# A change to a kernel

A Trainium2 kernel in Tile. Each change is traced through the code before it is run; then its result is given, and at the end why.

## The inputs

From the reference program:

~~~python
D_MODEL = 1024
BATCH = 1
SEQ = 512
DEPTH = 2
ROPE_BASE = 10000.0
NORM_EPS = 1e-6
MLA_HEADS = D_MODEL // 128
MLA_QK_NOPE = 128
MLA_QK_ROPE = 64
MLA_V_DIM = 128
MLA_Q_LORA = 3 * D_MODEL // 8
MLA_KV_LORA = D_MODEL // 8
ATTN_Q_BLOCK = 128
POOL_WINDOWS = (2, 4, 8, 16)
POOL_GROUPS = len(POOL_WINDOWS)
POOL_GROUP_DIM = D_MODEL // POOL_GROUPS
MIX_A = MLA_HEADS * MLA_V_DIM
MIX_B = POOL_GROUPS * POOL_GROUP_DIM
EVEN_MIX = MIX_A + MIX_B
EVEN_SPLITS = (MLA_Q_LORA, MLA_Q_LORA + MLA_KV_LORA, MLA_Q_LORA + MLA_KV_LORA + MLA_QK_ROPE,
               MLA_Q_LORA + MLA_KV_LORA + MLA_QK_ROPE + MIX_B)
EVEN_IN = EVEN_SPLITS[-1] + EVEN_MIX
RET_HEADS = D_MODEL // 256
RET_DK = 256
RET_DV = 512
RET_CHUNK = 128
RET_QK = RET_HEADS * RET_DK
RET_V = RET_HEADS * RET_DV
ODD_IN = 2 * RET_QK + 2 * RET_V
N_EVEN = (DEPTH + 1) // 2
N_ODD = DEPTH // 2
kernel_name = 'hybrid_mla_pool_retention_encoder'
_drawn_inputs = setup_inputs
def setup_inputs(seed: int = 0) -> dict:
    key = jax.random.key(seed)
    ks = jax.random.split(key, 24)
    f32 = jnp.float32
    nrm = lambda k, shape, scale: jax.random.normal(k, shape, f32) * scale
    gain = lambda k, shape: 1.0 + 0.05 * jax.random.normal(k, shape, f32)
    x = jax.random.normal(ks[0], (BATCH, SEQ, D_MODEL), f32)
    positions = (jnp.arange(SEQ, dtype=jnp.int32)[None, :]
                 + jax.random.randint(ks[1], (BATCH, 1), 0, 4096, dtype=jnp.int32))
    base_decay = jnp.log(2.0 ** (5.0 + jnp.arange(RET_HEADS, dtype=f32)) - 1.0)
    return {
        'x': x,
        'positions': positions,
        'a_norm_g': gain(ks[2], (N_EVEN, D_MODEL)),
        'a_w_in': nrm(ks[3], (N_EVEN, D_MODEL, EVEN_IN), D_MODEL ** -0.5),
        'a_q_norm_g': gain(ks[4], (N_EVEN, MLA_Q_LORA)),
        'a_w_uq': nrm(ks[5], (N_EVEN, MLA_Q_LORA, MLA_HEADS * (MLA_QK_NOPE + MLA_QK_ROPE)), MLA_Q_LORA ** -0.5),
        'a_kv_norm_g': gain(ks[6], (N_EVEN, MLA_KV_LORA)),
        'a_w_ukv': nrm(ks[7], (N_EVEN, MLA_KV_LORA, MLA_HEADS * (MLA_QK_NOPE + MLA_V_DIM)), MLA_KV_LORA ** -0.5),
        'a_pool_w': nrm(ks[8], (N_EVEN, POOL_GROUPS, POOL_GROUP_DIM, POOL_GROUP_DIM), POOL_GROUP_DIM ** -0.5),
        'a_pool_scale': 1.0 + 0.1 * jax.random.normal(ks[9], (N_EVEN, MIX_B), f32),
        'a_w_out': nrm(ks[10], (N_EVEN, EVEN_MIX, D_MODEL), EVEN_MIX ** -0.5),
        'r_norm_g': gain(ks[11], (N_ODD, D_MODEL)),
        'r_w_in': nrm(ks[12], (N_ODD, D_MODEL, ODD_IN), D_MODEL ** -0.5),
        'r_decay_fwd': base_decay[None, :] + 0.1 * jax.random.normal(ks[13], (N_ODD, RET_HEADS), f32),
        'r_decay_bwd': base_decay[None, :] + 0.1 * jax.random.normal(ks[14], (N_ODD, RET_HEADS), f32),
        'r_gn_g': gain(ks[15], (N_ODD, RET_V)),
        'r_w_out': nrm(ks[16], (N_ODD, RET_V, D_MODEL), RET_V ** -0.5),
        'final_norm_g': gain(ks[17], (D_MODEL,)),
    }
def setup_inputs(seed=0):
    import zlib
    import numpy as np
    out = dict(_drawn_inputs(seed))
    spreads = {}
    factors = {'a_q_norm_g': 8.0,
     'a_kv_norm_g': 8.0,
     'a_pool_scale': 5.135,
     'r_norm_g': 3.182,
     'r_gn_g': 6.355}
    for name, (base, spread) in spreads.items():
        noise = np.random.default_rng([zlib.crc32(name.encode()), seed]).standard_normal(out[name].shape)
        drawn = base * np.exp(spread * noise) if base else spread * noise
        out[name] = __import__('jax').numpy.asarray(drawn.astype(out[name].dtype))
    for name, factor in factors.items():
        out[name] = (out[name] * factor).astype(out[name].dtype)
    return out
~~~

## The kernel

This version passes the check below.

~~~python
import math
from contextlib import ExitStack
import numpy as np
import concourse.bass as bass
import concourse.tile as tile
from concourse import mybir
from concourse._compat import with_exitstack
from concourse.masks import make_identity
F32 = mybir.dt.float32
F32R = mybir.dt.float32r
I32 = mybir.dt.int32
I16 = mybir.dt.int16
AF = mybir.ActivationFunctionType
ALU = mybir.AluOpType
AX = mybir.AxisListType
P = 128
T = 512
DM = 1024
EPS = 1e-6
TWO_PI = 2.0 * math.pi
INV_2PI = 1.0 / TWO_PI
PIECES = (6.28125, 0.0019378662109375, -2.562999725341797e-06, 3.968374073792802e-09)
RND = 12582912.0
PI_LO = 3.1415925
WINDOWS = (2, 4, 8, 16)
PAD = 16
AN, QN, KVN, PSC, RN, GN = 0, 8, 11, 12, 20, 28
NVEC = 44
@with_exitstack
def trunk(ctx: ExitStack, tc: tile.TileContext, x, positions, a_norm_g, a_w_in, a_q_norm_g, a_w_uq,
          a_kv_norm_g, a_w_ukv, a_pool_w, a_pool_scale, a_w_out, r_norm_g, r_w_in, r_decay_fwd,
          r_decay_bwd, r_gn_g, r_w_out, final_norm_g, freqs, edges, x_turned, vectors, out):
    nc = tc.nc
    sb = ctx.enter_context(tc.tile_pool(name="sb", bufs=1))
    ps = ctx.enter_context(tc.tile_pool(name="ps", bufs=1, space=bass.MemoryType.PSUM))
    count = [0]
    BUFS = {"hT": 16, "xT": 8, "y": 8, "V": 8, "qk": 8, "pt": 8, "t": 9, "l1": 13,
            "raw": 4, "wH": 4, "wL": 3, "tw": 2, "x2": 2, "sm": 24}
    PBUFS = {"mm": 4, "sc": 2, "tr": 2}
    def S(tag, shape=(P, T), dt=F32):
        count[0] += 1
        return sb.tile(list(shape), dt, tag=tag, name=f"{tag}_{count[0]}", bufs=BUFS[tag])
    def C(name, shape, dt=F32):
        return sb.tile(list(shape), dt, tag=name, name=name, bufs=1)
    def PS(tag):
        count[0] += 1
        return ps.tile([P, T], F32, tag=tag, name=f"{tag}_{count[0]}", bufs=PBUFS[tag])
    mm = nc.tensor.matmul
    act = nc.scalar.activation
    V = nc.vector
    G = nc.gpsimd
    pin = tc.keep_in_program_order
    def f(ap):
        return ap.bitcast(F32)
    def mm3(pt, lH, lL, rH, rL, st, sp, pin=False):
        i = mm(pt, lhsT=lH, rhs=rH, start=st, stop=False)
        if pin:
            tc.keep_in_program_order(i)
        mm(pt, lhsT=lH, rhs=rL, start=False, stop=False)
        mm(pt, lhsT=lL, rhs=rH, start=False, stop=sp)
    cuts = [None, None]
    def split(src, tag):
        h = S(tag, dt=F32R)
        l = S(tag, dt=F32R)
        cuts[:] = nc.scalar.copy(h, src), V.tensor_sub(l, src, f(h))
        return h, l
    def wunit(src, *dims):
        return wsplit(*wload(src, *dims))
    def wload(src, *dims):
        n = int(np.prod(dims))
        names = "abc"[:len(dims)]
        pat = f"p ({' '.join(names)}) -> p {' '.join(names)}"
        kw = dict(zip(names, dims))
        raw = S("raw", (P, 1024))
        rv = raw[:, :n].rearrange(pat, **kw) if len(dims) > 1 else raw[:, :n]
        if isinstance(src, list):
            for i, one in enumerate(src):
                nc.sync.dma_start(rv[:, :, i], one)
        else:
            nc.sync.dma_start(rv, src)
        return raw, n, pat, kw, len(dims)
    def wsplit(raw, n, pat, kw, nd, cuts=1, then=lambda i: i):
        h = S("wH", (P, 1024), F32R)
        l = S("wL", (P, 1024), F32R)
        for i in range(cuts):
            c = slice(i * n // cuts, (i + 1) * n // cuts)
            then(nc.scalar.copy(h[:, c], raw[:, c]))
            then(V.tensor_sub(l[:, c], raw[:, c], f(h[:, c])))
        if nd > 1:
            return h[:, :n].rearrange(pat, **kw), l[:, :n].rearrange(pat, **kw)
        return h[:, :n], l[:, :n]
    mhalf = C("mhalf", (P, 8))[:, 0:4]
    cols = C("cols", (P, 48))[:, 0:NVEC]
    fq = C("fq", (P, 8))[:, 0:4]
    edge = C("edge", (P, 64))
    dec = C("dec", (P, 8))
    ssq = C("ssq", (P, 16))
    lg = C("lg", (P, 8))
    nlb = C("nlb", (P, 8))
    fsum = C("fsum", (P, 16))
    r2, nr2, r2s = [C(n, (P, 8))[:, 0:4] for n in ("r2", "nr2", "r2s")]
    C("fill", (P, 16))
    w_in = a_w_in[0]
    G.memset(mhalf, -0.5)
    nc.scalar.dma_start(cols, vectors)
    pin(nc.scalar.copy(fsum[:, 0:4], mhalf))
    xT = [S("xT") for _ in range(8)]
    xt = []
    def w_cols(w, c0):
        return wunit(w[:, c0:c0 + P].rearrange("(k p) n -> p k n", p=P), 8, P)
    raws = []
    def load_pair(q):
        raw = S("raw", (P, 1024))
        for i in range(2):
            k = 2 * q + i
            nc.sync.dma_start(xT[k], x_turned[k])
            nc.sync.dma_start(raw[:, i * 384:(i + 1) * 384], w_in[k * P:(k + 1) * P, 0:384])
        raws.append(raw)
    for q in range(3):
        load_pair(q)
    zero = S("t", dt=F32R)
    G.memset(f(zero), 0.0)
    warm = PS("sc")
    for i in range(8):
        mm(warm, lhsT=zero[:, 0:P], rhs=zero, start=True, stop=True)
    ident = C("ident", (P, P))
    make_identity(nc, ident)
    ones = C("ones", (P, P), F32R)
    G.memset(f(ones), 1.0)
    def col(i):
        return cols[:, i:i + 1]
    def pow_mhalf(sums, scale):
        v = S("sm", (P, 4))
        V.tensor_scalar(out=v, in0=sums, scalar1=scale, scalar2=EPS, op0=ALU.mult, op1=ALU.add)
        r = S("sm", (P, 4))
        G.tensor_tensor(out=r, in0=v, in1=mhalf, op=ALU.pow)
        return r
    def token_sums(sq):
        h, l = split(sq, "t")
        pt = PS("tr")
        tc.keep_in_program_order(mm(pt, lhsT=ones, rhs=h, start=True, stop=False))
        mm(pt, lhsT=ones, rhs=l, start=False, stop=True)
        sums = S("sm", (P, 4))
        junk = S("t")
        for t in range(4):
            tk = slice(t * P, (t + 1) * P)
            V.scalar_tensor_tensor(out=junk[:, tk], in0=pt[:, tk], scalar=1.0, in1=ident, op0=ALU.mult,
                                   op1=ALU.mult, accum_out=sums[:, t:t + 1])
        return sums
    def bcast(r, scale=1.0):
        if scale != 1.0:
            rs = S("sm", (P, 4))
            V.tensor_scalar(out=rs, in0=r, scalar1=scale, scalar2=1.0, op0=ALU.mult, op1=ALU.mult)
            r = rs
        rh = S("sm", (P, 4), F32R)
        V.tensor_copy(rh, r)
        rl = S("sm", (P, 4))
        V.tensor_sub(rl, r, f(rh))
        dh = S("t", dt=F32R)
        dl = S("t", dt=F32R)
        for t in range(4):
            tk = slice(t * P, (t + 1) * P)
            V.tensor_scalar(out=dh[:, tk], in0=ident, scalar1=f(rh)[:, t:t + 1], scalar2=1.0,
                            op0=ALU.mult, op1=ALU.mult)
            act(dl[:, tk], ident, AF.Copy, scale=rl[:, t:t + 1])
        pt = PS("tr")
        tc.keep_in_program_order(mm(pt, lhsT=ones, rhs=dh, start=True, stop=False))
        mm(pt, lhsT=ones, rhs=dl, start=False, stop=True)
        return pt
    later = []
    def tick(n):
        for _ in range(min(n, len(later))):
            later.pop(0)()
    def tables(ci, sgn, tag, work):
        r, k, kh, c, s = S(work), S(work), S(work), S(tag), S(tag)
        def ts(out, a, s1, s2, o0, o1):
            later.append(lambda: V.tensor_scalar(out=out, in0=a, scalar1=s1, scalar2=s2, op0=o0, op1=o1))
        def stt(out, a, sc, b, o1=ALU.add):
            later.append(lambda: V.scalar_tensor_tensor(out=out, in0=a, scalar=sc, in1=b, op0=ALU.mult, op1=o1))
        later.append(lambda: pin(V.tensor_scalar(out=r, in0=posf, scalar1=fq[:, ci:ci + 1], scalar2=1.0,
                                                 op0=ALU.mult, op1=ALU.mult)))
        ts(k, r, INV_2PI, RND, ALU.mult, ALU.add)
        ts(k, k, RND, 1.0, ALU.subtract, ALU.mult)
        ts(kh, k, 1.0 / 4096.0, RND, ALU.mult, ALU.add)
        ts(kh, kh, RND, 4096.0, ALU.subtract, ALU.mult)
        stt(k, kh, -1.0, k)
        for part in (kh, k):
            for pc in PIECES[:3]:
                stt(r, part, -pc, r)
        stt(k, kh, 1.0, k)
        stt(r, k, -PIECES[3], r)
        ts(k, r, INV_2PI, RND, ALU.mult, ALU.add)
        ts(k, k, RND, 1.0, ALU.subtract, ALU.mult)
        for pc in PIECES:
            stt(r, k, -pc, r)
        ts(r, r, PI_LO, -PI_LO, ALU.min, ALU.max)
        later.append(lambda: act(s, r, AF.Sin, scale=sgn))
        stt(k, r, -1.0, r, ALU.min)
        later.append(lambda: act(c, k, AF.Sin, bias=fq[:, 3:4]))
        return c, s
    hH, hL = [], []
    held = [PS("mm") for _ in range(3)]
    def x_pair(q):
        wh = S("wH", (P, 1024), F32R)
        wl = S("wL", (P, 1024), F32R)
        for i in range(2):
            k = 2 * q + i
            h = S("hT", dt=F32R)
            l = S("hT", dt=F32R)
            pin(act(h, xT[k], AF.Copy, scale=col(AN + k)))
            c = slice(i * 384, (i + 1) * 384)
            pin(nc.scalar.copy(wh[:, c], raws[q][:, c]))
            pin(V.scalar_tensor_tensor(out=l, in0=xT[k], scalar=col(AN + k), in1=f(h), op0=ALU.mult,
                                       op1=ALU.subtract))
            pin(V.tensor_sub(wl[:, c], raws[q][:, c], f(wh[:, c])))
            hH.append(h)
            hL.append(l)
        return [w[:, :768].rearrange("p (k n) -> p k n", k=2) for w in (wh, wl)]
    us = [x_pair(0)]
    load_pair(3)
    nc.sync.dma_start(fq, freqs)
    posf = S("x2")
    posi = S("V", dt=I32)
    nc.sync.dma_start(posi, positions[0].partition_broadcast(P))
    kv_raw = wload(w_in[:, 384:512].rearrange("(k p) n -> p k n", p=P), 8, P)
    for i in range(8):
        v = S("l1")
        nc.sync.dma_start(v, x[0, i // 2 * P:(i // 2 + 1) * P, i % 2 * T:(i % 2 + 1) * T])
        xt.append(v)
    for q in range(4):
        if q < 3:
            us.append(x_pair(q + 1))
        uH, uL = us[q]
        for k in (2 * q, 2 * q + 1):
            for m in range(3):
                ms = slice(m * P, (m + 1) * P)
                mm3(held[m], uH[:, k % 2, ms], uL[:, k % 2, ms], hH[k], hL[k], k == 0, k == 7)
    pin(V.tensor_copy(posf, posi))
    nc.sync.dma_start(edge, edges.partition_broadcast(P))
    nc.sync.dma_start(dec[:, 0:4], r_decay_fwd[0].partition_broadcast(P))
    nc.sync.dma_start(dec[:, 4:8], r_decay_bwd[0].partition_broadcast(P))
    def gemm_T(w, c0, nm, evac, hH, hL, first=None):
        for m in range(nm):
            uH, uL = wsplit(*first) if first else w_cols(w, c0 + m * P)
            pt = PS("mm")
            for k in range(8):
                mm3(pt, uH[:, k], uL[:, k], hH[k], hL[k], k == 0, k == 7)
            evac(m, pt)
            tick(2)
    cq = []
    def keep_R(m, pt):
        c = S("y")
        V.tensor_mul(c, pt, R)
        cq.append(c)
    for i in range(8):
        act(S("t"), xt[i], AF.Square, accum_out=ssq[:, i:i + 1])
    ss = S("sm", (P, 4))
    V.tensor_reduce(out=ss, in_=ssq[:, 0:8].rearrange("p (t q) -> p t q", q=2), axis=AX.X, op=ALU.add)
    R = C("R", (P, T))
    rp = bcast(pow_mhalf(ss, 1.0 / DM))
    nc.scalar.copy(R, rp)
    for m in range(3):
        keep_R(m, held[m])
    gemm_T(w_in, 384, 1, keep_R, hH, hL, kv_raw)
    raw = S("raw", (P, 1024))
    r3 = raw[:, 0:512].rearrange("p (k n) -> p k n", k=8)
    nc.sync.dma_start(r3, w_in[:, 512:576].rearrange("(k p) n -> p k n", p=P))
    u = S("wH", (P, 1024), F32R)
    u3 = u.rearrange("p (k n) -> p k n", k=8)
    nc.scalar.copy(u3[:, :, 0:64], r3)
    V.tensor_sub(u3[:, :, 64:128], r3, f(u3[:, :, 0:64]))
    krp = PS("sc")
    for k in range(8):
        mm(krp, lhsT=u3[:, k], rhs=hH[k], start=k == 0, stop=False)
        mm(krp, lhsT=u3[:, k], rhs=hL[k], start=False, stop=k == 7)
    def rope_rows(pt, c, s):
        raw = S("t")
        sw = S("t")
        t1 = S("t")
        nc.scalar.copy(raw, pt)
        for b in range(4):
            o = b ^ 1
            nc.sync.dma_start(sw[b * 32:(b + 1) * 32], raw[o * 32:(o + 1) * 32])
        V.tensor_mul(t1, raw, c)
        V.tensor_mul(sw, sw, s)
        V.tensor_add(t1, t1, sw)
        return t1
    kr = S("y")
    low = S("t")
    nc.scalar.copy(low[0:64], krp[64:128])
    V.tensor_add(low[0:64], krp[0:64], low[0:64])
    V.tensor_mul(kr[0:64], low[0:64], R[0:64])
    nc.scalar.copy(kr[64:128], kr[0:64])
    def norm_T(cs, n, gcol, scale):
        sq = S("t")
        act(sq, cs[0], AF.Square)
        for c in cs[1:]:
            s2 = S("t")
            act(s2, c, AF.Square)
            V.tensor_add(sq, sq, s2)
        yield
        r = pow_mhalf(token_sums(sq), 1.0 / n)
        yield
        rb = bcast(r, scale)
        H, L = [], []
        for i, c in enumerate(cs):
            t = S("t")
            V.scalar_tensor_tensor(out=t, in0=c, scalar=col(gcol + i), in1=rb, op0=ALU.mult, op1=ALU.mult)
            h, l = split(t, "l1")
            H.append(h)
            L.append(l)
        yield H, L
    GATE = 1600
    gp = C("gp", (P, 2, T))
    def gate_in(mt):
        def ev(m, pt):
            V.tensor_mul(gp[:, mt % 2], pt, R)
        gemm_T(w_in, GATE + mt * P, 1, ev, hH, hL)
    def gate_pair():
        act(gp, gp, AF.Silu)
    POOL = 576
    W = T + 2 * PAD
    WB = 576
    plu = {}
    def pool_in(gi):
        w = WINDOWS[gi]
        left = w // 2
        right = w - 1 - left
        dd = []
        def pool_ev(m, pt):
            u = S("pt", (P, WB))[:, :W]
            G.memset(u[:, 0:PAD], 0.0)
            G.memset(u[:, PAD + T:], 0.0)
            V.tensor_mul(u[:, PAD:PAD + T], pt, R)
            cur, n, step = u, W, 1
            while step < w:
                nx = S("pt", (P, WB))[:, :W]
                n -= step
                V.tensor_add(nx[:, 0:n], cur[:, 0:n], cur[:, step:step + n])
                cur = nx
                step *= 2
            at = PAD - left
            V.tensor_mul(cur[:, at:at + left], cur[:, at:at + left], edge[:, gi * 16:gi * 16 + left])
            if right:
                V.tensor_mul(cur[:, at + T - right:at + T], cur[:, at + T - right:at + T],
                             edge[:, gi * 16 + 8:gi * 16 + 8 + right])
            d = S("t")
            V.scalar_tensor_tensor(out=d, in0=cur[:, at:at + T], scalar=1.0 / w, in1=u[:, PAD:PAD + T],
                                   op0=ALU.mult, op1=ALU.subtract)
            dd.append(split(d, "qk"))
        gemm_T(w_in, POOL + gi * 256, 2, pool_ev, hH, hL)
        if gi % 2 == 0:
            plu[0] = wunit(a_pool_w[0, gi:gi + 2].rearrange("g (k p) n -> p (g k) n", p=P), 4, 256)
        return dd
    def pool_out(gi, dd, ytag, gated=False):
        plus = plu[0]
        res = []
        if not gated:
            gate_in(8 + gi * 2)
            gate_in(9 + gi * 2)
        gate_pair()
        for m in range(2):
            pt = PS("mm")
            for k in range(2):
                ms = slice(m * P, (m + 1) * P)
                mm3(pt, plus[0][:, (gi % 2) * 2 + k, ms], plus[1][:, (gi % 2) * 2 + k, ms],
                    dd[k][0], dd[k][1], k == 0, k == 1)
            y = S("t")
            V.scalar_tensor_tensor(out=y, in0=pt, scalar=col(PSC + gi * 2 + m), in1=gp[:, m],
                                   op0=ALU.mult, op1=ALU.mult)
            res.append(split(y, ytag))
        return res
    norms = [norm_T(cq[0:3], 384, QN, 192.0 ** -0.5), norm_T(cq[3:4], 128, KVN, 1.0)]
    for n in norms:
        next(n)
    dd = pool_in(0)
    for n in norms:
        next(n)
    gate_in(8)
    (qnH, qnL), (kvH, kvL) = [next(n) for n in norms]
    kvH, kvL = kvH[0], kvL[0]
    gate_in(9)
    ys = pool_out(0, dd, "y", True)
    uq = a_w_uq[0].rearrange("(k p) (h c) -> p k h c", p=P, c=192)
    ukv = a_w_ukv[0].rearrange("p (h c) -> p h c", c=256)
    wout = a_w_out[0]
    def w_out_quarter(kq, ys, evac):
        for mp in range(4):
            uH, uL = wunit(wout[kq * 512:(kq + 1) * 512, mp * 256:(mp + 1) * 256]
                           .rearrange("(k p) n -> p k n", p=P), 4, 256)
            for m2 in range(2):
                pt = PS("mm")
                for k in range(4):
                    mm3(pt, uH[:, k, m2 * P:(m2 + 1) * P], uL[:, k, m2 * P:(m2 + 1) * P],
                        ys[k][0], ys[k][1], k == 0, k == 3)
                evac(mp * 2 + m2, pt)
                tick(3)
    def add_xT(m, pt):
        V.tensor_add(xT[m], pt, xT[m])
    def values(g4):
        uH, uL = wunit(ukv[:, g4 * 4:(g4 + 1) * 4, 128:256], 4, P)
        uH = uH.rearrange("p a b -> p (a b)")
        uL = uL.rearrange("p a b -> p (a b)")
        vH, vL = [], []
        for t in range(4):
            pt = PS("mm")
            tk = slice(t * P, (t + 1) * P)
            mm3(pt, kvH[:, tk], kvL[:, tk], uH, uL, True, True)
            h, l = split(pt, "V")
            vH.append(h)
            vL.append(l)
        return vH, vL
    def q_rope(pair):
        uH, uL = wunit([uq[:, :, 2 * pair + i, 128:192] for i in range(2)], 3, 2, 64)
        pt = PS("mm")
        for k in range(3):
            mm3(pt, uH[:, k].rearrange("p a b -> p (a b)"), uL[:, k].rearrange("p a b -> p (a b)"),
                qnH[k], qnL[k], k == 0, k == 2)
        q = rope_rows(pt, CA, SA)
        s0 = S("l1", dt=F32R)
        s1 = S("l1", dt=F32R)
        nc.scalar.copy(s0[0:64], q[0:64])
        V.tensor_sub(s0[64:128], q[0:64], f(s0[0:64]))
        nc.scalar.copy(s1[64:128], q[64:128])
        V.tensor_sub(s1[0:64], q[64:128], f(s1[64:128]))
        return s0, s1
    knu = {}
    def qk_nope(h):
        uH, uL = wunit(uq[:, :, h, 0:128], 3, P)
        pt = PS("mm")
        for k in range(3):
            mm3(pt, uH[:, k], uL[:, k], qnH[k], qnL[k], k == 0, k == 2)
        q = split(pt, "qk")
        if h % 2 == 0:
            knu[0] = wunit(ukv[:, h:h + 2, 0:128], 2, P)
        uH, uL = knu[0]
        pt = PS("mm")
        mm3(pt, uH[:, h % 2], uL[:, h % 2], kvH, kvL, True, True)
        return q, split(pt, "qk")
    def scores(q, k, st):
        es = []
        for t in range(4):
            tk = slice(t * P, (t + 1) * P)
            pt = PS("sc")
            mm3(pt, q[0][:, tk], q[1][:, tk], k[0], k[1], True, False)
            mm(pt, lhsT=st[:, tk], rhs=KH, start=False, stop=False)
            mm(pt, lhsT=st[:, tk], rhs=KL, start=False, stop=True)
            mx = S("sm", (P, 4))
            V.tensor_reduce(out=mx[:, 0:1], in_=pt, axis=AX.X, op=ALU.max, negate=True)
            e = S("t")
            act(e, pt, AF.Exp, bias=mx[:, 0:1], accum_out=mx[:, 1:2])
            V.reciprocal(mx[:, 2:3], mx[:, 1:2])
            if t % 2:
                act(e, e, AF.Copy, scale=mx[:, 2:3])
            else:
                V.tensor_scalar_mul(e, e, mx[:, 2:3])
            es.append(e)
        return es
    def probs_T(es):
        pH, pL = [], []
        for j in range(4):
            pt = PS("tr")
            for t in range(4):
                nc.tensor.transpose(pt[:, t * P:(t + 1) * P], es[t][:, j * P:(j + 1) * P], ident)
            h, l = split(pt, "pt")
            pH.append(h)
            pL.append(l)
        return pH, pL
    def head_out(pp, vv, hc, g):
        pH, pL = pp
        pt = PS("mm")
        cs = slice(hc * P, (hc + 1) * P)
        for j in range(4):
            mm3(pt, vv[0][j][:, cs], vv[1][j][:, cs], pH[j], pL[j], j == 0, j == 3)
        y = S("t")
        V.tensor_mul(y, pt, g)
        return split(y, "y")
    CA, SA = tables(0, fq[:, 2:3], "l1", "V")
    ys += pool_out(1, pool_in(1), "y")
    w_out_quarter(2, ys, add_xT)
    tick(99)
    kq = rope_rows(kr, CA, SA)
    KH, KL = split(kq, "l1")
    vv = values(0)
    st = q_rope(0)
    qk = qk_nope(0)
    ys = []
    prev = None
    gate_in(0)
    for h in range(8):
        es = scores(qk[0], qk[1], st[h % 2])
        if prev is not None:
            ys.append(head_out(*prev))
        if h == 4:
            vv = values(1)
        if h < 7:
            qk = qk_nope(h + 1)
        if h < 7:
            gate_in(h + 1)
        if h % 2 == 0:
            gate_pair()
        if h == 4:
            w_out_quarter(0, ys, add_xT)
            ys = []
        if h % 2 == 0 and h < 6:
            nst = q_rope(h // 2 + 1)
        if h % 2 == 1:
            st = nst
        prev = (probs_T(es), vv, h % 4, gp[:, h % 2])
    dd2 = pool_in(2)
    ys.append(head_out(*prev))
    ys2 = pool_out(2, dd2, "V") + pool_out(3, pool_in(3), "V")
    cosr, sinr = tables(1, 1.0, "l1", "qk")
    w_out_quarter(1, ys, add_xT)
    tick(99)
    na = S("sm", (P, 8))
    V.scalar_tensor_tensor(out=na, in0=dec, scalar=-1.0, in1=dec, op0=ALU.mult, op1=ALU.min)
    ex = S("sm", (P, 8))
    act(ex, na, AF.Exp)
    den = S("sm", (P, 8))
    V.tensor_scalar(out=den, in0=ex, scalar1=2.0, scalar2=1.0, op0=ALU.add, op1=ALU.mult)
    V.reciprocal(den, den)
    z = S("sm", (P, 8))
    V.tensor_mul(z, ex, den)
    z2 = S("sm", (P, 8))
    V.tensor_mul(z2, z, z)
    acc8 = S("sm", (P, 8))
    V.tensor_scalar(out=acc8, in0=z2, scalar1=1.0 / 19, scalar2=1.0 / 17, op0=ALU.mult, op1=ALU.add)
    for n in range(15, 0, -2):
        V.tensor_mul(acc8, acc8, z2)
        V.tensor_scalar(out=acc8, in0=acc8, scalar1=1.0 / n, scalar2=1.0, op0=ALU.add, op1=ALU.mult)
    V.tensor_mul(acc8, acc8, z)
    V.tensor_scalar(out=lg, in0=dec, scalar1=0.0, scalar2=1.0, op0=ALU.min, op1=ALU.mult)
    V.scalar_tensor_tensor(out=lg, in0=acc8, scalar=-2.0, in1=lg, op0=ALU.mult, op1=ALU.add)
    V.tensor_scalar(out=nlb, in0=lg, scalar1=-1.0, scalar2=1.0, op0=ALU.mult, op1=ALU.mult)
    E = T + 3 * P
    idx = S("l1", (P, 1024), I16)[:, :E]
    idi = S("raw", (P, 1024), I32)[:, :E]
    G.iota(idi, pattern=[[1, E]], base=-3 * P, channel_multiplier=-1)
    G.tensor_copy(idx, idi)
    H2 = T // 2
    forms = [dict() for _ in range(4)]
    hH, hL = [None] * 8, [None] * 8
    wv = r_w_in[0].rearrange("(i two p) n -> p two i n", two=2, p=P)
    def vg_src(h, r, c, i):
        c0 = 4096 - c * 2048 + h * T
        return wv[:, r, 2 * i:2 * i + 2, c0:c0 + T]
    def load(tag, first, *more, then=lambda i: i):
        raw = S(tag, (P, 1024))
        v = raw.rearrange("p (a b) -> p a b", a=2)
        nc.sync.dma_start(v, first)
        for one in more:
            then(G.dma_start(v, one, accum_op=ALU.add))
        return raw
    def first_sums(h, then=lambda i: i):
        return [load("tw", vg_src(h, 0, 0, i), vg_src(h, 0, 1, i), then=then) for i in range(2)]
    tt0 = first_sums(0, pin)
    def close_layer(m, pt):
        V.tensor_add(xT[m], pt, xT[m])
        h = S("hT", dt=F32R)
        l = S("hT", dt=F32R)
        act(h, xT[m], AF.Copy, scale=col(RN + m))
        V.scalar_tensor_tensor(out=l, in0=xT[m], scalar=col(RN + m), in1=f(h), op0=ALU.mult, op1=ALU.subtract)
        hH[m], hL[m] = h, l
        for i, name in enumerate((("A11", "A21"), ("A12", "A22"))[m % 2]):
            forms[m // 2][name] = (h[:, i * H2:(i + 1) * H2], l[:, i * H2:(i + 1) * H2])
    w_out_quarter(3, ys2, close_layer)
    def sums_of_halves(i):
        e, o = S("t"), S("t")
        for z, m in ((e, 2 * i), (o, 2 * i + 1)):
            act(z, xT[m], AF.Copy, scale=col(RN + m))
        z3, z4 = S("t"), S("t")
        one, two = slice(0, H2), slice(H2, T)
        V.tensor_sub(z3[:, one], o[:, two], e[:, two])
        V.tensor_sub(z4[:, one], e[:, one], e[:, two])
        V.scalar_tensor_tensor(out=z3[:, two], in0=z3[:, one], scalar=-1.0, in1=e[:, one],
                               op0=ALU.mult, op1=ALU.subtract)
        V.scalar_tensor_tensor(out=z4[:, two], in0=o[:, one], scalar=-1.0, in1=z3[:, two],
                               op0=ALU.mult, op1=ALU.subtract)
        spare = ["l1"] * 6 + ["x2"] * 2
        for z, names in ((z3, ("S1", "S2")), (z4, ("S3", "S4"))):
            hl = []
            for j in range(2):
                tag = "pt" if z is z3 else spare[2 * i + j]
                hl.append(S(tag, dt=F32R))
            h, l = hl
            nc.scalar.copy(h, z)
            V.tensor_sub(l, z, f(h))
            for j, name in enumerate(names):
                forms[i][name] = (h[:, j * H2:(j + 1) * H2], l[:, j * H2:(j + 1) * H2])
    def decay(h):
        e = gp.rearrange("p a b -> p (a b)")[:, :E]
        V.tensor_scalar(out=e, in0=idx, scalar1=nlb[:, 4 + h:5 + h], scalar2=1.0, op0=ALU.mult, op1=ALU.mult)
        V.scalar_tensor_tensor(out=e, in0=idx, scalar=lg[:, h:h + 1], in1=e, op0=ALU.mult, op1=ALU.min)
        act(e, e, AF.Exp)
        return [e[:, (3 - j) * P:(3 - j) * P + T] for j in range(4)]
    wr = r_w_in[0]
    wo = r_w_out[0]
    acc = [[None] * 2 for _ in range(4)]
    ss2 = S("sm", (P, 8))
    def residual(hf):
        pts = [PS(tag) for tag in ("tr", "tr", "sc", "sc")]
        for t in range(4):
            for k in range(4):
                nc.tensor.transpose(pts[t][:, k * P:(k + 1) * P], xT[hf * 4 + k][:, t * P:(t + 1) * P], ident)
        yield
        for t in range(4):
            acc[t][hf] = S("xT")
            nc.scalar.copy(acc[t][hf], pts[t])
        yield
        for t in range(4):
            act(S("t"), acc[t][hf], AF.Square, accum_out=ss2[:, hf * 4 + t:hf * 4 + t + 1])
        yield
    def qk_gemm(c0, n=2, then=None):
        pts = []
        def ev(m, pt):
            pts.append(pt)
            if then and m == 0:
                then()
        gemm_T(wr, c0, n, ev, hH, hL)
        return pts
    def rope_pair(pts, tag):
        a, b, c, d = S("t"), S("t"), S("t"), S("t")
        V.tensor_mul(a, pts[0], cosr)
        V.tensor_mul(c, pts[0], sinr)
        V.tensor_mul(b, pts[1], sinr)
        V.tensor_mul(d, pts[1], cosr)
        V.tensor_sub(a, a, b)
        V.tensor_add(c, c, d)
        return split(a, tag), split(c, tag)
    def vg(h, tt=None, behind=((), ()), mid=None):
        tags = dict(X=("mm", "mm"), Z=("mm", "tr"), Y=("mm", "sc"))
        ps_ = {n: [PS(t) for t in tt] for n, tt in tags.items()}
        def product(name, a, ws, first):
            for i in range(2):
                wh, wl = S("wH", (P, 1024), F32R), S("wL", (P, 1024), F32R)
                nc.scalar.copy(wh, ws[i])
                V.tensor_sub(wl, ws[i], f(wh))
                last = i == 1
                for p in range(2):
                    o = ps_[a][p]
                    for k2 in range(2):
                        c = slice(k2 * T, (k2 + 1) * T)
                        lh, ll = (x[:, p * P:(p + 1) * P] for x in forms[2 * i + k2][name])
                        mm(o, lhsT=lh, rhs=wh[:, c], start=first and i == 0 and k2 == 0, stop=False,
                           skip_group_check=True)
                        mm(o, lhsT=lh, rhs=wl[:, c], start=False, stop=False, skip_group_check=True)
                        mm(o, lhsT=ll, rhs=wh[:, c], start=False, stop=last and k2 == 1, skip_group_check=True)
        vv = [None] * 4
        gs = [None] * 4
        def value(t, src):
            sm = S("sm", (P, 4))
            act(src, src, AF.Copy, scale=nr2[:, t:t + 1], accum_out=sm[:, 0:1])
            V.tensor_scalar(out=sm[:, 1:2], in0=sm[:, 0:1], scalar1=-1.0 / T, scalar2=1.0, op0=ALU.mult, op1=ALU.mult)
            hh = S("V", dt=F32R)
            ll = S("V", dt=F32R)
            act(hh, src, AF.Identity, bias=sm[:, 1:2])
            V.scalar_tensor_tensor(out=ll, in0=src, scalar=sm[:, 1:2], in1=f(hh), op0=ALU.add, op1=ALU.subtract)
            vv[t] = (hh, ll)
        rng = range(2)
        def src(r, c, i):
            return vg_src(h, r, c, i)
        b11 = [load("raw", src(0, 0, i)) for i in rng]
        if tt is None:
            tt = first_sums(h)
        with ExitStack() as queue:
            for i in behind[0]:
                queue.enter_context(tc.issue_after(i.ins))
            product("A11", "X", b11, True)
        if mid:
            mid()
        p1 = [S("t") for _ in rng]
        for p in rng:
            nc.scalar.copy(p1[p], ps_["X"][p])
        b22 = [load("raw", src(1, 1, i)) for i in rng]
        with ExitStack() as queue:
            for i in behind[1]:
                queue.enter_context(tc.issue_after(i.ins))
            product("S1", "Z", tt, True)
        v = [S("t") for _ in rng]
        for p in rng:
            V.tensor_add(v[p], ps_["Z"][p], p1[p])
        t3 = [load("raw", src(0, 1, i), src(1, 1, i), then=pin) for i in rng]
        for i in rng:
            V.tensor_add(tt[i], tt[i], b22[i])
        product("S4", "Z", b22, False)
        b21 = [load("raw", src(1, 0, i)) for i in rng]
        product("S2", "Y", tt, True)
        u2 = [S("t") for _ in rng]
        for p in rng:
            V.tensor_add(u2[p], ps_["Y"][p], p1[p])
            V.tensor_add(u2[p], ps_["Z"][p], u2[p])
            value(p, u2[p])
        for i in rng:
            V.tensor_add(tt[i], tt[i], b21[i])
        product("S3", "Y", t3, False)
        for p in rng:
            V.tensor_add(v[p], ps_["Y"][p], v[p])
            value(2 + p, v[p])
        product("A12", "X", b21, False)
        for p in rng:
            gs[p] = S("l1")
            act(gs[p], ps_["X"][p], AF.Silu, scale=r2[:, p:p + 1])
        product("A22", "Y", tt, False)
        for p in rng:
            c = S("l1")
            V.tensor_add(c, ps_["Y"][p], p1[p])
            act(c, c, AF.Silu, scale=r2[:, 2 + p:3 + p])
            gs[2 + p] = c
        return vv, gs
    def r_scores(q, k, ds, tag):
        ss = []
        for j in range(4):
            tk = slice(j * P, (j + 1) * P)
            pt = PS("sc")
            for i in range(2):
                mm3(pt, k[i][0][:, tk], k[i][1][:, tk], q[i][0], q[i][1], i == 0, i == 1, i == 0 and j == 0)
            s = S("t")
            V.scalar_tensor_tensor(out=s, in0=pt, scalar=r2s[:, j:j + 1], in1=ds[j], op0=ALU.mult, op1=ALU.mult)
            ss.append(split(s, tag))
        return ss
    def r_head_out(ss, vv, gs, tag):
        ys = []
        sq = S("sm", (P, 4))
        def turn(t):
            pt = PS("tr")
            for m in range(4):
                nc.tensor.transpose(pt[:, m * P:(m + 1) * P], gs[t][:, m * P:(m + 1) * P], ident)
            ys.append(split(pt, tag))
        for t in range(4):
            tk = slice(t * P, (t + 1) * P)
            pt = PS("mm")
            for j in range(4):
                mm3(pt, ss[j][0][:, tk], ss[j][1][:, tk], vv[j][0], vv[j][1], j == 0, j == 3)
            V.tensor_mul(gs[t], pt, gs[t])
            act(S("t"), pt, AF.Square, scale=r2[:, t:t + 1], accum_out=sq[:, t:t + 1])
            if t:
                turn(t - 1)
        return ys, sq, lambda: turn(3)
    def out_scale(sq):
        rs = pow_mhalf(sq, 1.0 / T)
        V.tensor_mul(rs, rs, r2)
        return rs
    def out_weights(h, i, hf):
        raw = wload(wo[h * T + i * 256:h * T + (i + 1) * 256, hf * T:(hf + 1) * T]
                    .rearrange("(k p) n -> p k n", p=P), 2, T)[0]
        wh, wl = S("wH", (P, 1024), F32R), S("wL", (P, 1024), F32R)
        for k in range(2):
            g = col(GN + h * 4 + i * 2 + k)
            c = slice(k * T, (k + 1) * T)
            act(wh[:, c], raw[:, c], AF.Copy, scale=g)
            V.scalar_tensor_tensor(out=wl[:, c], in0=raw[:, c], scalar=g, in1=f(wh[:, c]),
                                   op0=ALU.mult, op1=ALU.subtract)
        return wh, wl
    def r_out(h, ys, rs, last=False, mid=None):
        for hf in range(2):
            us = [out_weights(h, i, hf) for i in range(2)]
            for t in range(4):
                n = 2 if last and hf == 1 and t == 3 else 1
                for c in range(n):
                    cs = slice(c * T // n, (c + 1) * T // n)
                    pt = PS("mm")
                    for k in range(4):
                        ks = slice(k * P, (k + 1) * P)
                        w = slice((k % 2) * T + cs.start, (k % 2) * T + cs.stop)
                        mm3(pt[:, :T // n], ys[t][0][:, ks], ys[t][1][:, ks], us[k // 2][0][:, w],
                            us[k // 2][1][:, w], k == 0, k == 3)
                    if mid and hf == 0 and t == 0:
                        mid()
                    a = acc[t][hf][:, cs]
                    V.scalar_tensor_tensor(out=a, in0=pt[:, :T // n], scalar=rs[:, t:t + 1], in1=a,
                                           op0=ALU.mult, op1=ALU.add)
                    if last:
                        finish(t, hf, c, n)
    gF = []
    scaled = {}
    mean = {}
    def finish(t, hf, c, n):
        cs = slice(c * T // n, (c + 1) * T // n)
        a = acc[t][hf][:, cs]
        junk = S("t")
        at = 8 + c if n > 1 else hf * 4 + t
        if n > 1 and c == n - 1:
            V.scalar_tensor_tensor(out=junk[:, cs], in0=a, scalar=1.0, in1=a, op0=ALU.mult, op1=ALU.mult,
                                   accum_out=fsum[:, at:at + 1])
        else:
            act(junk[:, cs], a, AF.Square, accum_out=fsum[:, at:at + 1])
        if c == 0:
            scaled[t, hf] = S("t")
        if c == n - 1 and n > 1:
            i = V.scalar_tensor_tensor(out=mean[t][:, 0:1], in0=fsum[:, at:at + 1], scalar=1.0 / DM,
                                       in1=mean[t][:, 0:1], op0=ALU.mult, op1=ALU.add)
            with tc.issue_after(i.ins):
                V.tensor_mul(scaled[t, hf][:, cs], a, gF[hf][:, cs])
        else:
            V.tensor_mul(scaled[t, hf][:, cs], a, gF[hf][:, cs])
        if hf == 0:
            mean[t] = S("sm", (P, 4))
            V.tensor_scalar(out=mean[t][:, 0:1], in0=fsum[:, at:at + 1], scalar1=1.0 / DM, scalar2=EPS,
                            op0=ALU.mult, op1=ALU.add)
            return
        if c < n - 1 or n == 1:
            V.scalar_tensor_tensor(out=mean[t][:, 0:1], in0=fsum[:, at:at + 1], scalar=1.0 / DM,
                                   in1=mean[t][:, 0:1], op0=ALU.mult, op1=ALU.add)
        if c == n - 1:
            scale_out(t)
    def scale_out(t):
        s1 = mean[t][:, 2:3]
        G.tensor_tensor(out=s1, in0=mean[t][:, 0:1], in1=mhalf[:, 0:1], op=ALU.pow)
        def part(t, i, engine, queue):
            b, s = scaled[t, i], mean[t][:, 2:3]
            if engine is nc.scalar:
                act(b, b, AF.Copy, scale=s)
            else:
                engine.tensor_scalar(out=b, in0=b, scalar1=s, scalar2=1.0, op0=ALU.mult, op1=ALU.mult)
            queue.dma_start(out[0, t * P:(t + 1) * P, i * T:(i + 1) * T], b)
        if t < 3:
            part(t, 0, G, nc.sync)
        if t < 2:
            part(t, 1, G, nc.sync)
        if t == 3:
            part(2, 1, nc.scalar, nc.sync)
            part(3, 0, V, nc.sync)
            part(3, 1, nc.scalar, nc.scalar)
    pend = None
    for h in range(4):
        A, B = ("qk", "y") if h % 2 == 0 else ("y", "qk")
        if h == 0:
            res = [residual(0), residual(1)]
            next(res[0])
            pq = qk_gemm(0, 1)
            sums_of_halves(0)
            sums_of_halves(1)
            next(res[0])
            pq += qk_gemm(P, 1)
            pk = qk_gemm(1024, 1)
            sums_of_halves(2)
            sums_of_halves(3)
            q = rope_pair(pq, A)
            rotated = list(cuts)
            next(res[0])
            for _ in range(3):
                next(res[1])
        else:
            pq = qk_gemm(h * 256, then=pend[2])
            pk = qk_gemm(1024 + h * 256, 1)
            rs = out_scale(pend[1])
            q = rope_pair(pq, A)
        k = rope_pair(pk + qk_gemm(1024 + h * 256 + P, 1), A)
        if h == 0:
            rotated = (rotated, list(cuts))
            with tc.issue_after(cuts[1].ins):
                V.tensor_add(ss2[:, 0:4], ss2[:, 0:4], ss2[:, 4:8])
                V.tensor_copy(r2, pow_mhalf(ss2[:, 0:4], 1.0 / DM))
            V.tensor_scalar(out=nr2, in0=r2, scalar1=-1.0, scalar2=1.0, op0=ALU.mult, op1=ALU.mult)
            V.tensor_scalar(out=r2s, in0=r2, scalar1=0.0625, scalar2=1.0, op0=ALU.mult, op1=ALU.mult)
        else:
            r_out(h - 1, pend[0], rs)
        if h == 0:
            ss = []
            vv, gs = vg(h, tt0, rotated, lambda: ss.extend(r_scores(q, k, decay(0), B)))
        else:
            ss = r_scores(q, k, decay(h), B)
            vv, gs = vg(h)
        pend = r_head_out(ss, vv, gs, A)
    for i in range(2):
        gt = S("y" if A == "qk" else "qk")
        nc.scalar.dma_start(gt, final_norm_g[i * T:(i + 1) * T].partition_broadcast(P))
        gF.append(gt)
    rs = out_scale(pend[1])
    r_out(3, pend[0], rs, last=True, mid=pend[2])
_INS = ['x', 'positions', 'a_norm_g', 'a_w_in', 'a_q_norm_g', 'a_w_uq', 'a_kv_norm_g', 'a_w_ukv',
        'a_pool_w', 'a_pool_scale', 'a_w_out', 'r_norm_g', 'r_w_in', 'r_decay_fwd', 'r_decay_bwd',
        'r_gn_g', 'r_w_out', 'final_norm_g']
def _constants():
    def inv(dim):
        e = (np.arange(0, dim, 2, dtype=np.float32) / np.float32(dim)).astype(np.float64)
        return (np.float32(1.0) / np.power(10000.0, e).astype(np.float32)).astype(np.float32)
    p = np.arange(P)
    freqs = np.stack([inv(64)[p % 32], inv(256)[p], np.where(p % 64 < 32, -1.0, 1.0),
                      np.full(P, math.pi / 2)], axis=1).astype(np.float32)
    edges = np.ones((4, 2, 8), np.float32)
    for g, w in enumerate(WINDOWS):
        left = w // 2
        right = w - 1 - left
        for i in range(left):
            edges[g, 0, i] = w / (i + right + 1)
        for i in range(right):
            edges[g, 1, i] = w / (left + right - i)
    return freqs, edges.reshape(64)
def kernel(**inputs):
    import concourse.bacc as _bacc
    from concourse.bass_utils import run_bass_kernel_spmd as _run
    nc = _bacc.Bacc("TRN2", target_bir_lowering=False, num_devices=1, dynamic_dma_scratch_size=1024)
    arrays, args = {}, []
    given = {n: np.ascontiguousarray(inputs[n]) for n in _INS}
    given['freqs'], given['edges'] = _constants()
    given['x_turned'] = np.ascontiguousarray(given['x'][0].T).reshape(8, P, T)
    given['vectors'] = np.ascontiguousarray(np.concatenate(
        [given[n].reshape(-1, P) for n in ('a_norm_g', 'a_q_norm_g', 'a_kv_norm_g', 'a_pool_scale', 'r_norm_g',
                                           'r_gn_g')]).T)
    for name, a in given.items():
        arrays[f"in_{name}_dram"] = a
        args.append(nc.dram_tensor(f"in_{name}_dram", a.shape, mybir.dt.from_np(a.dtype), kind="ExternalInput").ap())
    args.append(nc.dram_tensor("out_0_dram", (1, T, DM), F32, kind="ExternalOutput").ap())
    with tile.TileContext(nc) as tc:
        trunk(tc, *args)
    r = _run(nc, [arrays], core_ids=[0])
    return r.results[0]["out_0_dram"]
~~~

## The check

Each version is built for the chip and then run in the instruction-level simulator with its race detector on. The run must end, and the outputs must be finite and agree with the reference within bounds. A version can fail by a data race, a semaphore race, a deadlock, NaN or inf, wrong values, a read of memory that it has not written, or a refusal by the build. The simulator fills memory that was never written with NaN and refuses most reads of bytes that still belong to an earlier tile. Tile gives a tile its slot at its first write; tiles of one tag take their slots in the order in which the code first writes them, while other ready work may be reordered; a deadlock over slots is found when the kernel is built.

## Change 1, to the kernel above

~~~diff
--- before.py
+++ after.py
@@ -34,7 +34,7 @@
     sb = ctx.enter_context(tc.tile_pool(name="sb", bufs=1))
     ps = ctx.enter_context(tc.tile_pool(name="ps", bufs=1, space=bass.MemoryType.PSUM))
     count = [0]
-    BUFS = {"hT": 16, "xT": 8, "y": 8, "V": 8, "qk": 8, "pt": 8, "t": 9, "l1": 13,
+    BUFS = {"hT": 16, "xT": 8, "y": 8, "V": 8, "qk": 8, "pt": 8, "t": 9, "l1": 14,
             "raw": 4, "wH": 4, "wL": 3, "tw": 2, "x2": 2, "sm": 24}
     PBUFS = {"mm": 4, "sc": 2, "tr": 2}
     def S(tag, shape=(P, T), dt=F32):
@@ -256,7 +256,7 @@
         act(S("t"), xt[i], AF.Square, accum_out=ssq[:, i:i + 1])
     ss = S("sm", (P, 4))
     V.tensor_reduce(out=ss, in_=ssq[:, 0:8].rearrange("p (t q) -> p t q", q=2), axis=AX.X, op=ALU.add)
-    R = C("R", (P, T))
+    R = S("x2")
     rp = bcast(pow_mhalf(ss, 1.0 / DM))
     nc.scalar.copy(R, rp)
     for m in range(3):
@@ -423,7 +423,10 @@
         V.tensor_sub(s0[64:128], q[0:64], f(s0[0:64]))
         nc.scalar.copy(s1[64:128], q[64:128])
         V.tensor_sub(s1[0:64], q[64:128], f(s1[64:128]))
-        return s0, s1
+        sw = S("l1", dt=F32R)
+        nc.scalar.copy(sw[64:128], q[0:64])
+        nc.scalar.copy(sw[0:64], q[64:128])
+        return s0, s1, sw
     knu = {}
     def qk_nope(h):
         uH, uL = wunit(uq[:, :, h, 0:128], 3, P)
@@ -437,14 +440,23 @@
         pt = PS("mm")
         mm3(pt, uH[:, h % 2], uL[:, h % 2], kvH, kvL, True, True)
         return q, split(pt, "qk")
-    def scores(q, k, st):
+    def scores(q, k, st, h):
         es = []
+        halves = (st[h % 2], st[2]) if h % 2 == 0 else (st[2], st[h % 2])
+        pts = [None] * 4
         for t in range(4):
             tk = slice(t * P, (t + 1) * P)
-            pt = PS("sc")
-            mm3(pt, q[0][:, tk], q[1][:, tk], k[0], k[1], True, False)
-            mm(pt, lhsT=st[:, tk], rhs=KH, start=False, stop=False)
-            mm(pt, lhsT=st[:, tk], rhs=KL, start=False, stop=True)
+            if t % 2 == 0:
+                pts[t] = PS("sc")
+            pt = pts[t]
+            mm3(pt, q[0][:, tk], q[1][:, tk], k[0], k[1], t % 2 == 0, False)
+            mm(pt, lhsT=st[h % 2][:, tk], rhs=KH, start=False, stop=t % 2 == 1)
+            if t % 2 == 0:
+                pts[t + 1] = PS("sc")
+                for u in range(2):
+                    rows = slice(u * 64, (u + 1) * 64)
+                    mm(pts[t + u], lhsT=halves[u][rows, (t + u) * P:(t + u + 1) * P], rhs=KL[rows], start=u == 1,
+                       stop=u == 0)
             mx = S("sm", (P, 4))
             V.tensor_reduce(out=mx[:, 0:1], in_=pt, axis=AX.X, op=ALU.max, negate=True)
             e = S("t")
@@ -488,7 +500,7 @@
     prev = None
     gate_in(0)
     for h in range(8):
-        es = scores(qk[0], qk[1], st[h % 2])
+        es = scores(qk[0], qk[1], st, h)
         if prev is not None:
             ys.append(head_out(*prev))
         if h == 4:
~~~

### Trace

1. Hunks in order.
 - `BUFS["l1"]` goes from 13 to 14: one more slot of P x 512 fp32, 2048 bytes per partition.
 - `R = C("R", (P, T))` becomes `R = S("x2")`: the private 2048-byte tile goes, and R shares tag `x2` (2 slots) with `posf` and two later tiles.
 - `q_rope` gains `sw = S("l1", dt=F32R)`, two ScalarE copies into its halves, and returns three tiles.
 - `scores` takes `h`, allocates `sc` banks in pairs, and replaces the 128-row KL matmul with two 64-row matmuls from `halves`, one into `pts[t]` and one into `pts[t+1]`, with altered start and stop flags.
 - The call becomes `scores(qk[0], qk[1], st, h)`.

2. Space. The tag `R` gave up 2048 bytes and `l1` gained 2048. The largest `l1` tile is `(P, 1024)` in I16, also 2048 bytes, so the slot size does not move. Net growth is zero.

3. R under `x2`. Do three or four tiles collide there? First writes in order are `posf` (`pin(V.tensor_copy(posf, posi))`), then R (`nc.scalar.copy(R, rp)`), then the two `spare` entries `x2` reached at `i = 3` in `sums_of_halves`. The first two fill both slots. `posf` is last read by `tables(1, ...)`, drained before layer two. R is last read in `pool_in(3)` and the gates. Both finish without needing the spare tiles, so the third and fourth writes only wait. `keep_R` finds R at call time, after it has been bound. Nothing breaks here.

4. Arithmetic of the new scores. For even h, `s0[0:64]` holds the rounded query and `s0[64:128]` its remainder; `kr` is duplicated over both halves, so `st[h % 2]` times KH gives both KH terms. The KL term now needs only the rounded query: rows 0:64 of `s0` times `KL[0:64]`, or rows 64:128 of `sw`, written by `nc.scalar.copy(sw[64:128], q[0:64])`. For odd h, `halves` is `(st[2], s1)`: rows 0:64 of `sw` come from `q[64:128]`, and rows 64:128 of `s1` hold the rounded odd query. The operands match; the dropped remainder-times-KL product is of second order.

5. Flags and banks. At t = 0, `pts[0]` is started by mm3 (`t % 2 == 0`), gets KH, then KL at u = 0 with stop. `pts[1]` is started by the u = 1 KL matmul and closed at t = 1 by the KH matmul with `stop=t % 2 == 1`. At t = 2 and 3 the same happens. Each group has one start and it comes first. Could the two row tiles collide in PSUM? The Trainium skill's PSUM page says different row tiles must not write one bank at once; here they write `pts[t]` and `pts[t+1]`, two different `sc` tiles, and PSUM tiles are padded to a bank. The 128-row matmul on `pts[1]` that follows the 64-row one spans the same row groups, and the TensorE page has matmuls start and complete in program order. Two `sc` slots suffice for each pair.

6. New copies. ScalarE reads SBUF at partition 0 and writes at 64, or the reverse, both quadrant starts, just as the retained copy `kr[64:128]` from `kr[0:64]` is shaped. All 128 rows of `sw` are written before use. These operands are legal.

7. Slots of `l1`: does one extra slot carry the extra tile? Tiles alive when `q_rope(0)` writes:
 - `norm_T` for cq[0:3]: 3 pairs, 6 tiles (`qnH`, `qnL`), read through `qk_nope(7)`.
 - `norm_T` for cq[3:4]: 2 tiles, read through `qk_nope(7)`.
 - `CA`, `SA`: 2 tiles, read through `q_rope(3)`, called at h = 4.
 - `KH`, `KL`: 2 tiles, read through `scores` at h = 7.
 That makes 12. The eight `xt` tiles are long released.

8. The old count was 13, leaving one rotating slot although `q_rope` wrote two tiles. How did that build? With 13, `s0` took the last slot, `scores(0)` used only `s0`, then `s0` released and `s1` was written for head 1, then the next pair's `s0` followed `s1`. The chain s0, s1, s0', s1' through one slot is workable, because each head needed only its own tile. The constant 13 is therefore consistent with 12 held tiles.

9. Now run the new version with 14, two rotating slots. First writes in code order: `s0` by `nc.scalar.copy(s0[0:64], q[0:64])` takes slot 13; `s1` by `nc.scalar.copy(s1[64:128], ...)` takes slot 14; `sw` by `nc.scalar.copy(sw[64:128], q[0:64])` finds none free and must wait for a release.
 - `s0` releases after its last reader, in `scores` at h = 0, up to t = 3.
 - `s1` releases after its last reader, in `scores` at h = 1.
 - `scores(0)` at t = 0 issues `mm(pts[1], lhsT=halves[1][64:128, ...], rhs=KL[64:128])` with `halves[1] = st[2]`, which is `sw`.
 So `sw` waits for `s0` or `s1`, and the work that would free either waits for `sw`.

10. Could reordering free one of the 12 instead? Tiles of a tag keep their order, so `sw` cannot take a slot ahead of `s1`. `CA` and `SA` need `q_rope(1)` to `q_rope(3)` to finish, and their `rope_rows` tiles use tag `t`, first written after `es[1]` of head 0. `es[1]` needs `pts[1]`, which needs `sw`. `qnH`, `qnL` and `kvH`, `kvL` need `qk_nope(7)`, whose `qk` tiles come four per head over 8 slots, so only one head ahead can fit before `scores(0)` releases its own. `KH` and `KL` need all heads. Only `es[0]` can complete, since `pts[0]` needs no `sw`, and it frees no `l1` slot. The cycle has no exit.

11. Weighing. R's move, the split KL matmuls, the flags and the copies all close. The `l1` count does not: 12 held plus three needed tiles makes 15 before head 0 can finish, against 14 slots. It is met on every schedule and is a cycle over slots, which is found while the kernel is built, before any value exists. The forecast is a deadlock at the first `scores` call.

Verdict before the run: it deadlocks (chance of passing: 4 in 100).

### Result

The version deadlocked.

~~~text
DeadlockException: Deadlock detected!
Tile tw_1078_4646 (needed by I-4647, InstDMACopy from kernel.py::563) is waiting for a slot of tag 'tw' of pool 'sb' (bufs=2); all of that tag's slots are held by tw_770_3323, tw_771_3326.
Tile l1_250_1113 (needed by I-1114, InstTensorCopy from kernel.py::427) is waiting for a slot of tag 'l1' of pool 'sb' (bufs=14); all of that tag's slots are held by l1_132_578, l1_133_579, l1_135_584, l1_136_585, l1_138_590, l1_139_591, l1_146_613, l1_147_614, l1_163_679, l1_164_680, l1_224_1037, l1_225_1038, l1_248_1107, l1_249_1108.
Tile tr_308_1346 (needed by I-1347, InstMatmult from kernel.py::476) is waiting for a slot of tag 'tr' of pool 'ps' (bufs=2); all of that tag's slots are held by tr_302_1328, tr_305_1337.
Tile wH_384_1630 (needed by I-1632, InstTensorCopy from kernel.py::87) is waiting for a slot of tag 'wH' of pool 'sb' (bufs=4); all of that tag's slots are held by wH_331_1433, wH_337_1453, wH_343_1467, wH_375_1602.
Tile wL_376_1603 (needed by I-1605, InstTensorTensor from kernel.py::88) is waiting for a slot of tag 'wL' of pool 'sb' (bufs=3); all of that tag's slots are held by wL_332_1434, wL_338_1454, wL_344_1468.
Tile raw_431_1821 (needed by I-1822, InstDMACopy from kernel.py::80) is waiting for a slot of tag 'raw' of pool 'sb' (bufs=4); all of that tag's slots are held by raw_374_1600, raw_383_1628, raw_387_1661, raw_425_1801.
If the tiles on a line above must be live at the same time, raise bufs= for their tag or give some of them another tag.
  line 918, in kernel: with tile.TileContext(nc) as tc:
~~~

## Trying a fix

Steps 7, 9 and 10 found it: `l1_250_1113`, refused at `kernel.py::427`, is `sw`, and the fourteen named holders are the twelve long-lived tiles plus `s0` and `s1`. It needs a slot elsewhere: tag `tw` stands unused until `first_sums(0, pin)`.

~~~diff
--- before.py
+++ after.py
@@ -424,5 +424,5 @@
         nc.scalar.copy(s1[64:128], q[64:128])
         V.tensor_sub(s1[0:64], q[64:128], f(s1[64:128]))
-        sw = S("l1", dt=F32R)
+        sw = S("tw", dt=F32R)
         nc.scalar.copy(sw[64:128], q[0:64])
         nc.scalar.copy(sw[0:64], q[64:128])
~~~

`l1` then needs 12 + 2 = 14 slots, which it has. At most two `sw` tiles overlap, because the next pair's is made at even h and the old one ends after odd h; `tw` has two slots of 4096 bytes, so space does not grow. `tt0` now waits until the last `sw` tiles are read, all earlier in the code. The remaining risk is a fault in the split score matmuls that the deadlock hid. Chance of passing: 86 in 100.

The patched version passed the check.

The run confirms that `sw` in `tw` ends the deadlock, and the split matmuls passed with it, though the patched version was not run on a chip. The patch cures the fault and keeps the whole change. The count "12 + 2 = 14" is more than `l1` must have: with `sw` in `tw`, `s0` and `s1` could again share one slot as in step 8, so 13 should be enough by the code, though that count was not run. The patch adds a wait: "stands unused until `first_sums(0, pin)`" is true of code order alone, since `tw_770_3323` and `tw_771_3326` already held both slots; those early loads now wait for the attention heads.

## Why change 1 failed

The deciding rule is the stated one, slots at a tile's first write and in code order within a tag, together with the code: up to the last tile that the first consumer needs before it can release any, a tag must hold every tile first written in code order and not yet released, even one that this consumer does not read.

Before the change, `s0` and `s1` could share one slot because each head read its own tile. Head 0 does not read `s1`, but it reads `sw`, and `sw` is first written after `s1`, so all three had to hold slots before head 0 could release `s0`. The other tags in the message were likely held up behind the same wait.

On a chip. The build stops while the instructions are being ordered, so no program exists and nothing reaches a chip.

The trace in hindsight. Steps 7, 9 and 10 decided it and hold. Step 5 is false where the 128-row matmul "spans the same row groups": the 64-row KL matmul covers two groups of 32 rows, the 128-row one all four. The deadlock does not depend on it. The patched version keeps those matmuls and passed in the simulator, which leaves unsettled whether writes from the two shapes to one bank are safe on a chip. Step 8's reading of one slot rotating through `s0` and `s1` fits the starting kernel, which passed with 13.

To carry over. When a change adds a tile to a tag, count the long-lived holders and then every unreleased tile of the tag in the order of first writes, up to the last one that the first consumer needs before it can release any. A tile that this consumer does not read still counts if it is written before that last one.
